# A change to a kernel

A Trainium2 kernel in Tile. Each change is traced through the code before it is run; then its result is given, and at the end why.

## The inputs

From the reference program:

~~~python
D_MODEL = 2048
BATCH = 1
SEQ = 256
DEPTH = 2
N_META = 16
MIX_WIDTH = D_MODEL
V_DIM = 128
QK_NOPE = 128
QK_ROPE = 64
QK_DIM = QK_NOPE + QK_ROPE
ATT_HEADS = (MIX_WIDTH // 2) // V_DIM
ATT_WIDTH = ATT_HEADS * V_DIM
Q_LORA = 512
KV_LORA = 256
HY_WIDTH = MIX_WIDTH - ATT_WIDTH
HY_ORDER = 2
SHORT_CONV = 3
FILT_EMB = 33
FILT_BANDS = (FILT_EMB - 1) // 2
FILT_ORDER = 64
DECAY_TARGET = 1e-2
FAST_DECAY_PCT = 0.3
SLOW_DECAY_PCT = 1.5
D_FF = -(-8 * D_MODEL // (3 * 256)) * 256
ROPE_THETA = 10000.0
Q_BLOCK = 128
EPS = 1e-6
IN_COLS = Q_LORA + KV_LORA + QK_ROPE + (HY_ORDER + 1) * HY_WIDTH
kernel_name = 'hybrid_mla_hyena_encoder'
_drawn_inputs = setup_inputs
def setup_inputs(seed: int = 0) -> dict:
    key = jax.random.key(seed)
    ks = jax.random.split(key, 32)
    def nrm(k, shape, scale):
        return jax.random.normal(k, shape, jnp.float32) * scale
    return {
        'x': nrm(ks[0], (BATCH, SEQ, D_MODEL), 1.0),
        'meta_tokens': nrm(ks[1], (N_META, D_MODEL), 1.0),
        'norm_mix_g': 1.0 + nrm(ks[2], (DEPTH, D_MODEL), 0.02),
        'w_in': nrm(ks[3], (DEPTH, D_MODEL, IN_COLS), D_MODEL ** -0.5),
        'q_lat_g': 1.0 + nrm(ks[4], (DEPTH, Q_LORA), 0.02),
        'kv_lat_g': 1.0 + nrm(ks[5], (DEPTH, KV_LORA), 0.02),
        'w_uq': nrm(ks[6], (DEPTH, Q_LORA, ATT_HEADS * QK_DIM), Q_LORA ** -0.5),
        'w_ukv': nrm(ks[7], (DEPTH, KV_LORA, ATT_HEADS * (QK_NOPE + V_DIM)), KV_LORA ** -0.5),
        'q_norm_g': 1.0 + nrm(ks[8], (DEPTH, QK_DIM), 0.02),
        'k_norm_g': 1.0 + nrm(ks[9], (DEPTH, QK_DIM), 0.02),
        'conv_w': nrm(ks[10], (DEPTH, SHORT_CONV, (HY_ORDER + 1) * HY_WIDTH), SHORT_CONV ** -0.5),
        'conv_b': nrm(ks[11], (DEPTH, (HY_ORDER + 1) * HY_WIDTH), 0.02),
        'filt_w1': nrm(ks[12], (DEPTH, FILT_EMB, FILT_ORDER), FILT_EMB ** -0.5),
        'filt_b1': nrm(ks[13], (DEPTH, FILT_ORDER), 0.1),
        'filt_freq1': 1.0 + nrm(ks[14], (DEPTH, FILT_ORDER), 0.1),
        'filt_w2': nrm(ks[15], (DEPTH, FILT_ORDER, FILT_ORDER), FILT_ORDER ** -0.5),
        'filt_b2': nrm(ks[16], (DEPTH, FILT_ORDER), 0.1),
        'filt_freq2': 1.0 + nrm(ks[17], (DEPTH, FILT_ORDER), 0.1),
        'filt_w3': nrm(ks[18], (DEPTH, FILT_ORDER, 2 * HY_WIDTH), FILT_ORDER ** -0.5),
        'hy_skip': nrm(ks[19], (DEPTH, HY_WIDTH), 1.0),
        'attn_out_g': 1.0 + nrm(ks[20], (DEPTH, ATT_WIDTH), 0.02),
        'hy_out_g': 1.0 + nrm(ks[21], (DEPTH, HY_WIDTH), 0.02),
        'w_out': nrm(ks[22], (DEPTH, MIX_WIDTH, D_MODEL), MIX_WIDTH ** -0.5),
        'norm_ffn_g': 1.0 + nrm(ks[23], (DEPTH, D_MODEL), 0.02),
        'w_gate': nrm(ks[24], (DEPTH, D_MODEL, D_FF), D_MODEL ** -0.5),
        'w_up': nrm(ks[25], (DEPTH, D_MODEL, D_FF), D_MODEL ** -0.5),
        'w_down': nrm(ks[26], (DEPTH, D_FF, D_MODEL), D_FF ** -0.5),
    }
def setup_inputs(seed=0):
    import zlib
    import numpy as np
    out = dict(_drawn_inputs(seed))
    spreads = {}
    factors = {'q_lat_g': 4.885,
     'q_norm_g': 5.168,
     'k_norm_g': 4.579,
     'attn_out_g': 3.438,
     'hy_out_g': 3.797,
     'norm_ffn_g': 3.564}
    for name, (base, spread) in spreads.items():
        noise = np.random.default_rng([zlib.crc32(name.encode()), seed]).standard_normal(out[name].shape)
        drawn = base * np.exp(spread * noise) if base else spread * noise
        out[name] = __import__('jax').numpy.asarray(drawn.astype(out[name].dtype))
    for name, factor in factors.items():
        out[name] = (out[name] * factor).astype(out[name].dtype)
    return out
~~~

## The kernel

This version passes the check below.

~~~python
import math
from contextlib import ExitStack
import concourse.bass as bass
import concourse.tile as tile
from concourse import mybir
from concourse.masks import make_identity
from concourse._compat import with_exitstack
F32 = mybir.dt.float32
F32R = mybir.dt.float32r
AF = mybir.ActivationFunctionType
ALU = mybir.AluOpType
AX = mybir.AxisListType
P = 128
T = 272
NM = 16
KT = 16
NL = 2
DFF_T = 44
FF_CHUNKS = ((0, 16), (16, 16), (32, 12))
HEADS = 8
EPS = 1e-6
SCALE = 192.0 ** -0.5
C_GM, C_GF, C_GQL, C_GKL = 0, 16, 32, 36
C_QN, C_QR, C_QRS, C_KN, C_KR, C_KRS = 38, 39, 40, 41, 42, 43
C_W0, C_W1, C_W2, C_CB = 44, 68, 92, 116
C_AG, C_HG = 140, 148
C_B1, C_F1, C_B2, C_F2 = 156, 157, 158, 159
C_T0 = 160
NP = 161
TS = 306
NR = 18
RAW_BUFS = 3
SPLIT_W = 512
SPLIT_BUFS = 6
HEAP = 112
GB = 3
CHAINS = ("dma", "hi", "lo")
PREP = 2
NEARLY = 2
QV = 3
SCHED = (
    dict(lat=1, nets=0, pair=(4, 4, 11, 11), tab=16, conv=(14, 15, 17, 18), gq=1, gp=2, gt=3, gl=1, gw=2, gm=1, gf=3, gk=2, gu=3, gy=2, uw=(1, 3), fe=1),
    dict(lat=0, nets=0, pair=(2, 6, 9, 11), tab=14, conv=(12, 17, 17, 22), gq=2, gp=2, gt=1, gl=1, gw=2, gm=1, gf=1, gk=2, gu=2, gy=2, uw=(1,), fe=1),
)
@with_exitstack
def tile_hybrid_encoder(ctx: ExitStack, tc: tile.TileContext, a: dict):
    nc = tc.nc
    PS = bass.MemoryType.PSUM
    cpool = ctx.enter_context(tc.tile_pool(name="cpool", bufs=1))
    heap = ctx.enter_context(tc.tile_pool(name="heap", bufs=HEAP))
    rawp = ctx.enter_context(tc.tile_pool(name="rawp", bufs=RAW_BUFS))
    hip = ctx.enter_context(tc.tile_pool(name="hip", bufs=SPLIT_BUFS))
    lop = ctx.enter_context(tc.tile_pool(name="lop", bufs=SPLIT_BUFS))
    smallp = ctx.enter_context(tc.tile_pool(name="smallp", bufs=24))
    remp = ctx.enter_context(tc.tile_pool(name="remp", bufs=4))
    psg = ctx.enter_context(tc.tile_pool(name="psg", bufs=GB, space=PS))
    psa = ctx.enter_context(tc.tile_pool(name="psa", bufs=8 - GB, space=PS))
    MM = nc.tensor.matmul
    TR = nc.tensor.transpose
    chains = {}
    def chain(key, bi):
        if key in CHAINS:
            if key in chains:
                tc.add_manual_dep(
                    bi.ins, chains[key],
                    mybir.DependencyInfo(mybir.DependencyClass.NoSync, mybir.DependencyReason.DATA),
                    reason="stream order")
            chains[key] = bi.ins.name
        return bi
    uid = [0]
    def nm(s):
        uid[0] += 1
        return f"{s}_{uid[0]}"
    def HT(name, dt=F32):
        return heap.tile([P, T], dt, tag="t1", name=nm(name))
    def SM(name):
        return smallp.tile([P, 1], F32, tag="s1", name=nm(name))
    def PG(name):
        return psg.tile([P, 512], F32, tag="g", name=nm(name))
    def PA(name):
        return psa.tile([P, 512], F32, tag="a", name=nm(name))
    ident = cpool.tile([P, P], F32, name="ident")
    make_identity(nc, ident)
    ones = cpool.tile([P, P], F32, name="ones")
    nc.gpsimd.memset(ones, 1.0)
    epsb = cpool.tile([P, 1], F32, name="epsb")
    nc.gpsimd.memset(epsb, EPS)
    par = cpool.tile([P, NL * NP], F32, name="par")
    nc.scalar.dma_start(out=par, in_=a["par"])
    cosT = cpool.tile([P, T], F32, name="cosT")
    sinT = cpool.tile([P, T], F32, name="sinT")
    def pc(l, c):
        return par[:, l * NP + c : l * NP + c + 1]
    hq = [cpool.tile([P, 4, T], F32, name=f"h{q}") for q in range(4)]
    h = [hq[m // 4][:, m % 4, :] for m in range(KT)]
    def split(hi, lo, src, g=None, chained=False, pool=False):
        if g is None:
            h_ = nc.scalar.copy(out=hi, in_=src)
            l_ = (nc.gpsimd if pool else nc.vector).tensor_tensor(
                out=lo, in0=src, in1=hi.bitcast(F32), op=ALU.subtract)
            if chained:
                chain("hi", h_)
                if not pool:
                    chain("lo", l_)
        else:
            nc.scalar.activation(hi, src, AF.Copy, scale=g)
            nc.vector.scalar_tensor_tensor(
                out=lo, in0=src, scalar=g, in1=hi.bitcast(F32), op0=ALU.mult, op1=ALU.subtract
            )
    def load(src, rows, width, name):
        t = HT(name)
        nc.sync.dma_start(out=t[:rows, :width], in_=src)
        return t
    def load_raw(src, ncols, name):
        raw = rawp.tile([P, 2048], F32, tag="raw", name=nm(name))
        chain("dma", nc.sync.dma_start(out=raw[:, :ncols], in_=src))
        return raw
    class Parts:
        def __init__(self, src, ncols, name, pool=()):
            self.tiles, self.name = [], name
            if src is None:
                return
            raw = load_raw(src, ncols, name)
            for c in range(0, ncols, SPLIT_W):
                self.more(raw, c, min(SPLIT_W, ncols - c), c // SPLIT_W in pool)
        def more(self, raw, c, w, pool=False):
            hi = hip.tile([P, SPLIT_W], F32R, tag="hi", name=nm(self.name + "h"))
            lo = lop.tile([P, SPLIT_W], F32R, tag="lo", name=nm(self.name + "l"))
            split(hi[:, :w], lo[:, :w], raw[:, c : c + w], chained=True, pool=pool)
            self.tiles.append((hi, lo))
        def at(self, c, n=P):
            hi, lo = self.tiles[c // SPLIT_W]
            o = c % SPLIT_W
            return hi[:, o : o + n], lo[:, o : o + n]
    def mm3(ps, lh, ll, rh, rl, first, last):
        MM(ps, lhsT=lh, rhs=rh, start=first, stop=False)
        MM(ps, lhsT=lh, rhs=rl, start=False, stop=False)
        MM(ps, lhsT=ll, rhs=rh, start=False, stop=last)
    def gemm_tile(ps, src, nk, xs, t0, name, pool=()):
        parts = Parts(src, nk * P, name, pool)
        for k in range(nk):
            wh, wl = parts.at(k * P)
            xh, xl = xs[k]
            mm3(ps[:, : T - t0], wh, wl, xh[:, t0:T], xl[:, t0:T], k == 0, k == nk - 1)
    def rstd(acc, n, t0, name, more=None):
        w = slice(t0, T)
        ps = PA(name + "s")
        MM(ps[:, : T - t0], lhsT=ones, rhs=acc[:, w], start=True, stop=more is None)
        if more is not None:
            MM(ps[:, : T - t0], lhsT=ones, rhs=more[:, w], start=False, stop=True)
        t = HT(name + "r")
        rsqrt(t, HT(name + "r0"), HT(name + "m"), ps[:, : T - t0], w, n)
        return t
    def rsqrt(t, r0, m, psw, w, n):
        nc.scalar.activation(t[:, w], psw, AF.Ln, bias=epsb[:, 0:1], scale=1.0 / n)
        nc.scalar.activation(r0[:, w], t[:, w], AF.Exp, scale=-0.5)
        nc.vector.tensor_scalar(out=m[:, w], in0=psw, scalar1=1.0 / n, scalar2=EPS,
                                op0=ALU.mult, op1=ALU.add)
        nc.scalar.activation(t[:, w], r0[:, w], AF.Square)
        nc.vector.scalar_tensor_tensor(out=t[:, w], in0=t[:, w], scalar=-0.5, in1=m[:, w],
                                       op0=ALU.mult, op1=ALU.mult)
        nc.vector.scalar_tensor_tensor(out=t[:, w], in0=t[:, w], scalar=1.5, in1=r0[:, w],
                                       op0=ALU.add, op1=ALU.mult)
    class Sum2:
        def __init__(self, name):
            self.acc = self.more = None
            self.name = name
        def add(self, src, t0=0, eng=None, pool_sq=False):
            w = slice(t0, T)
            sq = HT(self.name + "q")
            if pool_sq:
                nc.gpsimd.tensor_tensor(out=sq[:, w], in0=src, in1=src, op=ALU.mult)
            else:
                nc.scalar.activation(sq[:, w], src, AF.Square)
            if self.acc is None:
                self.acc = sq
            else:
                (eng or nc.gpsimd).tensor_tensor(out=self.acc[:, w], in0=self.acc[:, w], in1=sq[:, w], op=ALU.add)
    class Normed:
        def __init__(self, l, gcol, t0, name):
            self.l, self.gcol, self.t0, self.name = l, gcol, t0, name
            self.x = []
            self.sum = Sum2(name)
        def split(self, m):
            w = slice(self.t0, T)
            hi, lo = HT(self.name + "h", F32R), HT(self.name + "l", F32R)
            split(hi[:, w], lo[:, w], h[m][:, w], pc(self.l, self.gcol + m))
            self.x.append((hi, lo))
        def square(self, m):
            self.sum.add(h[m][:, self.t0 : T], self.t0)
        def add(self, m):
            self.split(m)
            self.square(m)
        def rstd(self):
            return rstd(self.sum.acc, 2048, self.t0, self.name, self.sum.more)
    TWO_PI = 2.0 * math.pi
    TP_HI = 6.28125
    TP_LO = TWO_PI - TP_HI
    MAGIC = 1.5 * 2.0 ** 23
    last_fn = [None]
    def ln_exp_tables():
        with tc.issue_after(last_fn[0].ins):
            nc.scalar.preload_act_table_set("natural_log_exp_and_others")
    fw = cpool.tile([64, NL * P], F32, name="fw")
    zT = cpool.tile([64, T], F32, name="zT")
    st = [[cpool.tile([P, TS], F32R, name=f"st{i}_{l}") for i in range(2)] for l in range(NL)]
    def sine(ps, l, cb, cf):
        x, k = HT("sx"), HT("sk")
        x, k = x[:64], k[:64]
        nc.vector.tensor_scalar(out=x, in0=ps, scalar1=pc(l, cb)[:64], scalar2=pc(l, cf)[:64],
                                op0=ALU.add, op1=ALU.mult)
        nc.vector.tensor_scalar(out=k, in0=x, scalar1=1.0 / TWO_PI, scalar2=MAGIC,
                                op0=ALU.mult, op1=ALU.add)
        nc.vector.tensor_scalar(out=k, in0=k, scalar1=MAGIC, scalar2=None, op0=ALU.subtract)
        nc.vector.scalar_tensor_tensor(out=x, in0=k, scalar=-TP_HI, in1=x, op0=ALU.mult, op1=ALU.add)
        nc.vector.scalar_tensor_tensor(out=x, in0=k, scalar=-TP_LO, in1=x, op0=ALU.mult, op1=ALU.add)
        nc.vector.tensor_scalar(out=x, in0=x, scalar1=3.1415925, scalar2=-3.1415925,
                                op0=ALU.min, op1=ALU.max)
        last_fn[0] = nc.scalar.activation(k, x, AF.Sin)
        return k
    def filter_nets():
        h1, h2 = [], []
        for l in range(NL):
            ps = PA("f1")
            MM(ps[:64, :T], lhsT=fw[:33, l * P : l * P + 64], rhs=zT[:33], start=True, stop=True)
            h1.append(sine(ps[:64, :T], l, C_B1, C_F1))
        yield
        for l in range(NL):
            ps = PA("f2")
            MM(ps[:64, :T], lhsT=fw[:64, l * P + 64 : (l + 1) * P], rhs=h1[l], start=True, stop=True)
            h2.append(sine(ps[:64, :T], l, C_B2, C_F2))
        ln_exp_tables()
        yield
        for l in range(NL):
            st1, st2 = st[l]
            nc.gpsimd.memset(st1.bitcast(F32), 0.0)
            nc.gpsimd.memset(st2.bitcast(F32), 0.0)
            for d, e, n in ((0, 0, 265), (265, 256, 9), (288, 265, 7), (297, 265, 7)):
                src, o = h2[l][:, e : e + n], slice(d, d + n)
                nc.scalar.copy(out=st1[:64, o], in_=src)
                nc.scalar.copy(out=st2[:64, o], in_=src)
                nc.vector.tensor_tensor(out=st1[64:, o], in0=src, in1=st1[:64, o].bitcast(F32), op=ALU.subtract)
        yield
    nx = Normed(0, C_GM, 0, "nm")
    pre = [PG("pre") for _ in range(3)]
    raws = [rawp.tile([P, 2048], F32, tag="raw", name=nm("first")) for _ in range(3)]
    for q in range(4):
        for m in ((0, 2), (2, 4)) if q == 0 else ((0, 4),):
            nc.sync.dma_start(out=hq[q][:, m[0] : m[1], :], in_=a["xT"][:, 4 * q + m[0] : 4 * q + m[1], :])
            if m[0] == 0:
                for b in range(3):
                    nc.sync.dma_start(out=raws[b][:, 512 * q : 512 * (q + 1)],
                                      in_=a["w_in"][0, b][:, 512 * q : 512 * (q + 1)])
    nc.scalar.preload_act_table_set("natural_log_exp_and_others")
    parts = [Parts(None, 0, "pre") for _ in range(3)]
    odd = Sum2("nm")
    for q in range(4):
        for m in range(4 * q, 4 * q + 4):
            nx.split(m)
        for b in range(3):
            parts[b].more(raws[b], 512 * q, 512, b == PREP)
        for m in range(4 * q, 4 * q + 4):
            if m % 2:
                odd.add(h[m], 0, nc.gpsimd, True)
            else:
                nx.sum.add(h[m], 0, nc.vector)
        for k in range(4 * q, 4 * q + 4):
            for b in range(3):
                wh, wl = parts[b].at(k * P)
                mm3(pre[b][:, :T], wh, wl, nx.x[k][0], nx.x[k][1], k == 0, k == KT - 1)
    nx.sum.more = odd.acc
    nc.scalar.dma_start(out=fw, in_=a["fw"])
    nc.scalar.dma_start(out=zT[:33], in_=a["zT"])
    nc.scalar.dma_start(out=cosT, in_=a["cosT"])
    nc.scalar.dma_start(out=sinT, in_=a["sinT"])
    CH = ((0, 128), (128, 240), (240, 272))
    def drive(fill, threads):
        live, todo = [], sorted(threads, key=lambda x: x[0])
        i = 0
        done = False
        while not done or live or todo:
            if not done:
                done = next(fill, "end") == "end"
            while todo and (todo[0][0] <= i or done):
                live.append(todo.pop(0)[1])
            live = [t for t in live if next(t, "end") != "end"]
            i += 1
    for l in range(NL):
        last = l == NL - 1
        sched = SCHED[l]
        def gap(key):
            for _ in range(sched[key]):
                yield
        q0 = NM if last else 0
        w = slice(q0, T)
        NT = T - q0
        qch = ((16, 144), (144, 272)) if last else ((16, 144), (144, 272), (0, 16))
        r1 = nx.rstd()
        xs = nx.x
        def w_in(b, t0, name):
            if l == 0 and b < 3:
                return pre[b]
            ps = (PA if l == 0 and b < 7 else PG)(name)
            gemm_tile(ps, a["w_in"][l, b], KT, xs, t0, name, sched["uw"] if name == "u" else ())
            return ps
        def latent(b0, n, t0, name, raws=None, s=None, pss=None):
            w = slice(t0, T)
            raws = [] if raws is None else raws
            s = s or Sum2(name)
            for i in range(n):
                ps = pss[i] if pss else w_in(b0 + i, t0, name)
                c = HT(name + "c")
                nc.vector.tensor_tensor(out=c[:, w], in0=ps[:, : T - t0], in1=r1[:, w], op=ALU.mult)
                s.add(c[:, w], t0)
                raws.append(c)
            return raws, s
        def latent_norm(raws, s, t0, gcol, width, name):
            w = slice(t0, T)
            r = rstd(s.acc, width, t0, name)
            out = []
            for i, c in enumerate(raws):
                nc.vector.scalar_tensor_tensor(out=c[:, w], in0=c[:, w], scalar=pc(l, gcol + i),
                                               in1=r[:, w], op0=ALU.mult, op1=ALU.mult)
                hi, lo = HT(name + "h", F32R), HT(name + "l", F32R)
                split(hi[:, w], lo[:, w], c[:, w])
                out.append((hi, lo))
            return out
        SW = ((0, 32), (32, 0), (64, 96), (96, 64))
        def rope_tables(cg, cgs):
            cg_, sg_ = HT("cg"), HT("sg")
            nc.gpsimd.tensor_scalar(out=cg_, in0=cosT, scalar1=pc(l, cg), scalar2=None, op0=ALU.mult)
            nc.gpsimd.tensor_scalar(out=sg_, in0=sinT, scalar1=pc(l, cgs), scalar2=None, op0=ALU.mult)
            return cg_, sg_
        def rope(src, tabs, t0):
            w = slice(t0, T)
            xsw, o = HT("rs"), HT("ro")
            for d, s in SW:
                nc.scalar.copy(out=xsw[d : d + 32, w], in_=src[s : s + 32])
            nc.vector.tensor_tensor(out=o[:, w], in0=src, in1=tabs[0][:, w], op=ALU.mult)
            nc.gpsimd.tensor_tensor(out=xsw[:, w], in0=xsw[:, w], in1=tabs[1][:, w], op=ALU.mult)
            nc.gpsimd.tensor_tensor(out=o[:, w], in0=o[:, w], in1=xsw[:, w], op=ALU.add)
            return o
        at = {}
        amix = [None] * HEADS
        sum_a = Sum2("sa")
        vs = [[None] * 4 for _ in CH]
        qps = [w_in(3 + i, q0, "ql") for i in range(NEARLY)] if l == 0 else []
        kvc, kvs = latent(0, 2, 0, "kv")
        kr = HT("kr")
        ps = w_in(2, 0, "kr")
        kvl = latent_norm(kvc, kvs, 0, C_GKL, 256, "kv")
        nc.vector.tensor_tensor(out=kr, in0=ps[:, :T], in1=r1, op=ALU.mult)
        qlc, qls = [], Sum2("ql")
        if qps:
            latent(3, NEARLY, q0, "ql", qlc, qls, qps)
        latent(3 + len(qps), QV - len(qps), q0, "ql", qlc, qls)
        parts = Parts(a["w_v"][l], 2048, "wv")
        for c, (c0, c1) in enumerate(CH):
            n = c1 - c0
            for half in range(2):
                ps = PA("v")
                for k in range(2):
                    wh, wl = parts.at(k * 1024 + half * 512, 512)
                    lh, ll = kvl[k][0][:, c0:c1], kvl[k][1][:, c0:c1]
                    MM(ps[:n], lhsT=lh, rhs=wh, start=k == 0, stop=False)
                    MM(ps[:n], lhsT=lh, rhs=wl, start=False, stop=False)
                    MM(ps[:n], lhsT=ll, rhs=wh, start=False, stop=k == 1)
                for j in range(2):
                    src = ps[:n, j * 256 : (j + 1) * 256]
                    hi = HT("vh", F32R)
                    nc.scalar.copy(out=hi[:n, :256], in_=src)
                    if c == 2:
                        nc.scalar.copy(out=hi[n : 2 * n, :256], in_=src)
                        lo = hi[2 * n : 3 * n]
                    else:
                        lo = HT("vl", F32R)
                    nc.vector.tensor_tensor(out=lo[:n, :256], in0=src, in1=hi[:n, :256].bitcast(F32), op=ALU.subtract)
                    vs[c][2 * half + j] = (hi, lo)
        latent(3 + QV, 4 - QV, q0, "ql", qlc, qls)
        def latents():
            at["qla"] = latent_norm(qlc, qls, q0, C_GQL, 512, "ql")
            ktab = rope_tables(C_KR, C_KRS)
            at["qtab"] = rope_tables(C_QR, C_QRS)
            krot = rope(kr, ktab, 0)
            khi, klo = HT("krh", F32R), HT("krl", F32R)
            split(khi, klo, krot)
            at["krot"] = (khi, klo)
            at["krsq"] = HT("krsq")
            nc.scalar.activation(at["krsq"], kr, AF.Square)
            yield
        def softmax(ps, n, rk, rq, name):
            mx, sm = SM("mx"), SM("sm")
            p = HT(name)
            nc.vector.tensor_tensor(out=p[:n], in0=ps[:n, :T], in1=rk[:n], op=ALU.mult)
            nc.vector.tensor_reduce(out=mx[:n], in_=p[:n], axis=AX.X, op=ALU.max)
            nc.vector.tensor_scalar(out=mx[:n], in0=mx[:n], scalar1=rq[1][:n], scalar2=None, op0=ALU.mult)
            nc.scalar.activation(p[:n], p[:n], AF.Exp, bias=mx[:n], scale=rq[0][:n], accum_out=sm[:n])
            nc.vector.reciprocal(out=sm[:n], in_=sm[:n])
            nc.vector.tensor_scalar(out=p[:n], in0=p[:n], scalar1=sm[:n], scalar2=None, op0=ALU.mult)
            return p
        def pair(pr):
            parts = Parts(a["w_qk"][l, pr], 2048, "wq")
            pst = []
            qla = at["qla"]
            for i in range(3):
                ps = PA("q")
                for k in range(4):
                    wh, wl = parts.at((i * 4 + k) * P)
                    mm3(ps[:, :NT], wh, wl, qla[k][0][:, w], qla[k][1][:, w], k == 0, k == 3)
                pst.append(ps[:, :NT])
            qrsq = HT("qrsq")
            def head_evict(ps, gcol, sqr, half, t0, name):
                w = slice(t0, T)
                hi, lo, sq = HT(name + "h", F32R), HT(name + "l", F32R), HT(name + "s")
                nc.scalar.activation(sq[:, w], ps, AF.Square)
                split(hi[:, w], lo[:, w], ps, pc(l, gcol))
                hs = slice(64 * half, 64 * half + 64)
                nc.gpsimd.tensor_tensor(out=sq[hs, w], in0=sq[hs, w], in1=sqr[hs, w], op=ALU.add)
                return hi, lo, sq
            nc.scalar.activation(qrsq[:, w], pst[2], AF.Square)
            qrot = rope(pst[2], at["qtab"], q0)
            qe = [head_evict(pst[j], C_QN, qrsq, j, q0, "qn") for j in range(2)]
            qr = []
            for j in range(2):
                hs = slice(64 * j, 64 * j + 64)
                oh = slice(64 - 64 * j, 128 - 64 * j)
                t = HT("qr", F32R)
                nc.scalar.copy(out=t[hs, w], in_=qrot[hs, w])
                nc.vector.tensor_tensor(out=t[oh, w], in0=qrot[hs, w], in1=t[hs, w].bitcast(F32), op=ALU.subtract)
                qr.append(t)
            ke = []
            for j in range(2):
                ps = PA("k")
                for k in range(2):
                    wh, wl = parts.at(1536 + (j * 2 + k) * P)
                    mm3(ps[:, :T], wh, wl, kvl[k][0], kvl[k][1], k == 0, k == 1)
                ke.append(head_evict(ps[:, :T], C_KN, at["krsq"], j, 0, "kn"))
            yield from gap("gq")
            nq = len(qch)
            rk = [rstd(ke[j][2], 192, 0, "kn") for j in range(2)]
            ps = PA("qn")
            for j in range(2):
                for c, (s0, s1) in enumerate(qch):
                    o = j * nq + c
                    s1 = max(s1, s0 + P)
                    MM(ps[:, o : o + 1], lhsT=qe[j][2][:, s0:s1], rhs=ones[:, :1], start=True, stop=True)
            rq, rqn = HT("rq"), HT("rqn")
            rsqrt(rq, HT("rqt"), HT("rqm"), ps[:, : 2 * nq], slice(0, 2 * nq), 192)
            nc.vector.tensor_scalar(out=rqn[:, : 2 * nq], in0=rq[:, : 2 * nq], scalar1=-SCALE, scalar2=None, op0=ALU.mult)
            nc.vector.tensor_scalar(out=rq[:, : 2 * nq], in0=rq[:, : 2 * nq], scalar1=SCALE, scalar2=None, op0=ALU.mult)
            yield from gap("gp")
            def scores(j):
                ps_ = []
                kh, kl = ke[j][:2]
                qh, ql = qe[j][:2]
                for c, (s0, s1) in enumerate(qch):
                    n = s1 - s0
                    o = j * nq + c
                    ps = PA("s")
                    pw = ps[:n, :T]
                    MM(pw, lhsT=qr[j][:, s0:s1], rhs=at["krot"][0], start=True, stop=False)
                    MM(pw, lhsT=qr[j][:, s0:s1], rhs=at["krot"][1], start=False, stop=False)
                    mm3(pw, qh[:, s0:s1], ql[:, s0:s1], kh, kl, False, True)
                    ps_.append(softmax(ps, n, rk[j], (rq[:, o : o + 1], rqn[:, o : o + 1]), "p"))
                return ps_
            def turn(p):
                pt = []
                for c, (c0, c1) in enumerate(CH):
                    n = c1 - c0
                    pp = PA("pt")
                    for (s0, s1), x in zip(qch, p):
                        TR(out=pp[:n, s0:s1], in_=x[: s1 - s0, c0:c1], identity=ident[: s1 - s0, : s1 - s0])
                    hi = HT("pth", F32R)
                    nc.scalar.copy(out=hi[:n, w], in_=pp[:n, w])
                    if c == 2:
                        nc.scalar.copy(out=hi[2 * n : 3 * n, w], in_=pp[:n, w])
                        lo = hi[n : 2 * n]
                    else:
                        lo = HT("ptl", F32R)
                    nc.vector.tensor_tensor(out=lo[:n, w], in0=pp[:n, w], in1=hi[:n, w].bitcast(F32), op=ALU.subtract)
                    pt.append((hi, lo))
                return pt
            def outp(j, pt):
                hd = 2 * pr + j
                po = PA("o")
                o = slice(j * P, (j + 1) * P)
                for c, (c0, c1) in enumerate(CH[:2]):
                    n = c1 - c0
                    mm3(po[:, :NT], vs[c][pr][0][:n, o], vs[c][pr][1][:n, o], pt[c][0][:n, w], pt[c][1][:n, w],
                        c == 0, False)
                MM(po[:, :NT], lhsT=vs[2][pr][0][:96, o], rhs=pt[2][0][:96, w], start=False, stop=True)
                hi, lo = HT("mh", F32R), HT("ml", F32R)
                sum_a.add(po[:, :NT], q0)
                split(hi[:, w], lo[:, w], po[:, :NT], pc(l, C_AG + hd))
                amix[hd] = (hi, lo)
            p0 = scores(0)
            yield
            t0_ = turn(p0)
            p1 = scores(1)
            yield
            outp(0, t0_)
            t1_ = turn(p1)
            yield
            outp(1, t1_)
            yield
        x0s = [None] * 8
        vvs = [None] * 8
        def stream_tile(j, b, t0):
            ps = w_in(b, t0, "u")
            w = slice(t0, T)
            u, c = HT("u"), HT("uc")
            nc.vector.tensor_tensor(out=u[:, w], in0=ps[:, : T - t0], in1=r1[:, w], op=ALU.mult)
            nc.scalar.activation(c[:, w], u[:, w], AF.Identity, scale=pc(l, C_W1 + j), bias=pc(l, C_CB + j))
            nc.vector.scalar_tensor_tensor(out=c[:, t0 + 1 : T], in0=u[:, t0 : T - 1], scalar=pc(l, C_W0 + j),
                                           in1=c[:, t0 + 1 : T], op0=ALU.mult, op1=ALU.add)
            nc.vector.scalar_tensor_tensor(out=c[:, t0 : T - 1], in0=u[:, t0 + 1 : T], scalar=pc(l, C_W2 + j),
                                           in1=c[:, t0 : T - 1], op0=ALU.mult, op1=ALU.add)
            return c
        def hyena_in():
            for i in range(8):
                x1 = stream_tile(8 + i, 7 + 2 * i, 0)
                yield
                v = stream_tile(16 + i, 8 + 2 * i, 0)
                nc.gpsimd.tensor_tensor(out=v, in0=v, in1=x1, op=ALU.mult)
                vvs[i] = v
                yield
            for i in range(8):
                x0s[i] = stream_tile(i, 23 + i, q0 - 2 if q0 else 0)
                yield
        sum_y = Sum2("sy")
        ymix = [None] * 8
        ft = {}
        def conv_tables():
            W = (256, 256, 256, 128)
            def loads(src, rows, widths, name):
                out, c = [], 0
                for wd in widths:
                    out.append((load(src[:rows, c : c + wd], rows, wd, name), wd))
                    c += wd
                return out
            def table(raws, name):
                out = []
                for raw, wd in raws:
                    hi, lo = HT(name + "h", F32R), HT(name + "l", F32R)
                    split(hi[:, :wd], lo[:, :wd], raw[:, :wd])
                    out.append((hi, lo))
                return out
            def rem_table(raws):
                out = []
                for raw, wd in raws:
                    t = HT("fr", F32R)
                    nc.scalar.copy(out=t[:96, :wd], in_=raw[:96, :wd])
                    nc.vector.tensor_tensor(out=t[64:96, :wd], in0=raw[64:96, :wd],
                                            in1=t[64:96, :wd].bitcast(F32), op=ALU.subtract)
                    out.append(t)
                return out
            r0 = loads(a["dft"], P, (256,) * 5, "ftw")
            yield from gap("gt")
            r1_ = loads(a["rdft"], 96, W, "frw")
            ft["main"] = table(r0, "ft")
            yield from gap("gt")
            r0 = loads(a["idft"], P, (T,) * 5, "itw")
            ft["rem"] = rem_table(r1_)
            yield from gap("gt")
            ft["inv"] = table(r0, "it")
            yield
        FT = {"R0": (((0, 0, 0),), (0, 0)), "R1": (((0, P, 1),), (0, P)),
              "I0": (((1, 0, 1),), (1, 0)), "I1": (((1, P, 0),), (1, P)),
              "PU": (((2, 0, 0), (2, P, 1)), (2, 0)),
              "PA": (((3, 0, 0), (3, P, 1)), (2, P)),
              "PB": (((4, 0, 0), (4, P, 1)), (3, 0))}
        def dft(ps, name, sig, first=True, last_=True):
            main, rem = sig
            blocks, (ri, ro) = FT[name]
            for x, (i, o, c) in enumerate(blocks):
                th, tl = ft["main"][i]
                sh, sl = main[c]
                mm3(ps, th[:, o : o + P], tl[:, o : o + P], sh[:, :256], sl[:, :256],
                    first and x == 0, False)
            MM(ps, lhsT=ft["rem"][ri][:96, ro : ro + P], rhs=rem[:96, :256], start=False, stop=last_)
        def rem_tile(name):
            t = HT(name, F32R)
            nc.gpsimd.memset(t.bitcast(F32)[:96, :256], 0.0)
            return t
        def rem_split(t, src, cs):
            nc.scalar.copy(out=t[0:NR, cs], in_=src)
            nc.scalar.copy(out=t[64 : 64 + NR, cs], in_=src)
            nc.vector.tensor_tensor(out=t[32 : 32 + NR, cs], in0=src, in1=t[0:NR, cs].bitcast(F32), op=ALU.subtract)
        def conv_group(g):
            st1, st2 = st[l]
            c0 = (g % 2) * 512
            wf, wb = (load(a["w3"][l, g // 2][:, c0 + d * 256 : c0 + (d + 1) * 256], P, 256, "w3") for d in range(2))
            dec = [load(a["dec"][g, c], P, 256, "dec") for c in range(2)]
            dec.append(load(a["dec"][g, 2][:50], 50, 256, "dec"))
            skip = load(a["skip"][l, g], NR, 256, "skip")
            yield from gap("gl")
            def parts_of(t, name):
                hi, lo = HT(name + "h", F32R), HT(name + "l", F32R)
                split(hi[:, :256], lo[:, :256], t[:, :256])
                return hi, lo
            w3 = []
            for op, x, y in ((ALU.add, wf, wb), (ALU.subtract, wb, wf)):
                t = HT("w3s")
                nc.gpsimd.tensor_tensor(out=t[:, :256], in0=x[:, :256], in1=y[:, :256], op=op)
                w3.append(t)
            yield from gap("gw")
            w3 = [parts_of(t, "w3") for t in w3]
            yield from gap("gm")
            def filt(c0, n):
                ps = PA("h")
                for x, (hi, lo) in enumerate(w3):
                    o = ps[:n, x * 256 : (x + 1) * 256]
                    MM(o, lhsT=st1[:, c0 : c0 + n], rhs=hi[:, :256], start=True, stop=False)
                    MM(o, lhsT=st2[:, c0 : c0 + n], rhs=lo[:, :256], start=False, stop=True)
                return ps
            fs = ([], [])
            for c in range(2):
                ps = filt(c * P, P)
                for x in range(2):
                    t = HT("fb")
                    nc.vector.tensor_tensor(out=t[:, :256], in0=ps[:, x * 256 : (x + 1) * 256],
                                            in1=dec[c][:, :256], op=ALU.mult)
                    fs[x].append(t)
            ps = filt(256, 50)
            q0_, q1_ = slice(0, NR), slice(32, 32 + NR)
            rs = []
            for x in range(2):
                t, u = HT("rt"), HT("ru")
                px = ps[:, x * 256 : (x + 1) * 256]
                nc.vector.tensor_tensor(out=t[q0_, :256], in0=px[q0_], in1=dec[2][q0_, :256], op=ALU.mult)
                if x == 0:
                    nc.vector.scalar_tensor_tensor(out=t[q0_, :256], in0=ps[q0_, 256:512], scalar=pc(l, C_T0)[q0_],
                                                   in1=t[q0_, :256], op0=ALU.mult, op1=ALU.add)
                    nc.gpsimd.tensor_tensor(out=t[q0_, :256], in0=t[q0_, :256], in1=skip[q0_, :256], op=ALU.add)
                nc.vector.tensor_tensor(out=u[q0_, :256], in0=px[q1_], in1=dec[2][q1_, :256], op=ALU.mult)
                nc.gpsimd.tensor_tensor(out=t[q0_, :256], in0=t[q0_, :256], in1=u[q0_, :256], op=ALU.add)
                rs.append(t)
            am, bm = [], []
            for lst, (d, r) in zip((am, bm), fs):
                for op in (ALU.add, ALU.subtract):
                    t = HT("av")
                    (nc.gpsimd if op == ALU.add else (nc.gpsimd if sched["fe"] else nc.vector)).tensor_tensor(out=t[:, :256], in0=d[:, :256], in1=r[:, :256], op=op)
                    lst.append(t)
            yield from gap("gf")
            am, bm = ([parts_of(t, "k") for t in x] for x in (am, bm))
            arem, brem = rem_tile("ar"), rem_tile("br")
            rem_split(arem, rs[0][q0_, :256], slice(0, 256))
            rem_split(brem, rs[1][q0_, :256], slice(0, 256))
            folded = []
            for i in range(2):
                vv = vvs[2 * g + i]
                f, r = HT("vf"), remp.tile([P, NR], F32, tag="r1", name=nm("vr"))
                for x, op in enumerate((ALU.add, ALU.subtract)):
                    nc.gpsimd.tensor_tensor(out=f[:, x * P : (x + 1) * P], in0=vv[:, 1 : P + 1],
                                            in1=vv[:, T - 1 : 143 : -1], op=op)
                    nc.gpsimd.tensor_tensor(out=r[:, 9 * x : 9 * x + 7], in0=vv[:, 129:136],
                                            in1=vv[:, 143:136:-1], op=op)
                    nc.gpsimd.tensor_copy(out=r[:, 9 * x + 7 : 9 * x + 9], in_=vv[:, 136::-136])
                folded.append((f, r))
            yield from gap("gk")
            A, B = (am, arem), (bm, brem)
            ker = {}
            for names in (("R0", "I0"), ("R1", "I1"), ("P",)):
                ps = PA("K" + names[0])
                for x, name in enumerate(names):
                    o = ps[:, x * 256 : (x + 1) * 256]
                    if name == "P":
                        dft(o, "PA", A, True, False)
                        dft(o, "PB", B, False, True)
                    else:
                        dft(o, name, B if x else A)
                for x, name in enumerate(names):
                    t = HT("K" + name)
                    nc.scalar.copy(out=t[:, :256], in_=ps[:, x * 256 : (x + 1) * 256])
                    ker[name] = t
            um = [(HT("uh", F32R), HT("ul", F32R)) for _ in range(2)]
            urem = rem_tile("ur")
            for i in range(2):
                f, r = folded[i]
                pp = PA("vt")
                for c in range(2):
                    TR(out=pp[:, c * P : (c + 1) * P], in_=f[:, c * P : (c + 1) * P], identity=ident)
                TR(out=pp[:NR, 2 * P : 3 * P], in_=r, identity=ident)
                cs = slice(i * P, (i + 1) * P)
                sg = [(um[c][0][:, cs], um[c][1][:, cs], pp[:, c * P : (c + 1) * P]) for c in range(2)]
                sg.append((urem[0:NR, cs], urem[32 : 32 + NR, cs], pp[:NR, 2 * P : 3 * P]))
                for hi, lo, src in sg:
                    nc.scalar.copy(out=hi, in_=src)
                nc.scalar.copy(out=urem[64 : 64 + NR, cs], in_=sg[2][2])
                for hi, lo, src in sg:
                    nc.vector.tensor_tensor(out=lo, in0=src, in1=hi.bitcast(F32), op=ALU.subtract)
            U = (um, urem)
            yield from gap("gu")
            ys = []
            def ysplit(y):
                hi, lo = HT("yh", F32R), HT("yl", F32R)
                split(hi[:, :256], lo[:, :256], y[:, :256])
                ys.append((hi, lo))
            for j in range(2):
                pu = PA("Ur")
                pr_, pi_ = pu[:, :256], pu[:, 256:]
                dft(pr_, f"R{j}", U)
                dft(pi_, f"I{j}", U)
                kre, kim = ker[f"R{j}"], ker[f"I{j}"]
                t = [HT("yp") for _ in range(4)]
                for tt, u_, k_ in ((t[0], pr_, kre), (t[1], pi_, kim), (t[2], pi_, kre), (t[3], pr_, kim)):
                    nc.vector.tensor_tensor(out=tt[:, :256], in0=u_[:, :256], in1=k_[:, :256], op=ALU.mult)
                nc.gpsimd.tensor_tensor(out=t[0][:, :256], in0=t[0][:, :256], in1=t[1][:, :256], op=ALU.add)
                nc.gpsimd.tensor_tensor(out=t[2][:, :256], in0=t[2][:, :256], in1=t[3][:, :256], op=ALU.subtract)
                ysplit(t[0])
                ysplit(t[2])
            pu = PA("Up")
            dft(pu[:, :256], "PU", U)
            t = HT("yp")
            nc.vector.tensor_tensor(out=t[:, :256], in0=pu[:, :256], in1=ker["P"][:, :256], op=ALU.mult)
            ysplit(t)
            yield from gap("gy")
            for i in range(2):
                m = 2 * g + i
                cs = slice(i * P, (i + 1) * P)
                po = PA("cv")
                for s in range(5):
                    it = ft["inv"][s]
                    mm3(po[:, :NT], ys[s][0][:, cs], ys[s][1][:, cs], it[0][:, w], it[1][:, w], s == 0, s == 4)
                y = HT("y")
                nc.vector.tensor_tensor(out=y[:, w], in0=po[:, :NT], in1=x0s[m][:, w], op=ALU.mult)
                sum_y.add(y[:, w], q0)
                hi, lo = HT("mh", F32R), HT("ml", F32R)
                split(hi[:, w], lo[:, w], y[:, w], pc(l, C_HG + m))
                ymix[m] = (hi, lo)
            yield
        def add_res(m, ps, r):
            psw = ps[:, :NT]
            nc.vector.tensor_tensor(out=psw, in0=psw, in1=r[:, w], op=ALU.mult)
            nc.vector.tensor_tensor(out=h[m][:, w], in0=h[m][:, w], in1=psw, op=ALU.add)
        def fill():
            yield from hyena_in()
            r_a = rstd(sum_a.acc, 1024, q0, "ra")
            for m in range(KT):
                ps = PG("wo")
                gemm_tile(ps, a["w_out"][l, 0, m], 8, amix, q0, "wo")
                add_res(m, ps, r_a)
                yield
        threads = [(sched["lat"], latents())] + [(t0, pair(p)) for p, t0 in enumerate(sched["pair"])]
        if not last:
            threads.append((sched["nets"], filter_nets()))
        threads.append((sched["tab"], conv_tables()))
        threads += [(t0, conv_group(g)) for g, t0 in enumerate(sched["conv"])]
        drive(fill(), threads)
        r_y = rstd(sum_y.acc, 1024, q0, "ry")
        nf = Normed(l, C_GF, q0, "nf")
        for m in range(KT):
            ps = (PA if m % 2 else PG)("wo")
            gemm_tile(ps, a["w_out"][l, 1, m], 8, ymix, q0, "wo")
            add_res(m, ps, r_y)
            nf.add(m)
        r2 = nf.rstd()
        xf = nf.x
        acts = {}
        def gate_up(c):
            f0, fn = FF_CHUNKS[c]
            for f in range(f0, f0 + fn):
                pg = PG("fg")
                gemm_tile(pg, a["w_gate"][l, f], KT, xf, q0, "wg")
                pu = PG("fu")
                gemm_tile(pu, a["w_up"][l, f], KT, xf, q0, "wu")
                t, u = HT("gt"), HT("up")
                nc.vector.tensor_tensor(out=t[:, w], in0=pg[:, :NT], in1=r2[:, w], op=ALU.mult)
                last_fn[0] = nc.scalar.activation(t[:, w], t[:, w], AF.Silu)
                nc.vector.tensor_tensor(out=u[:, w], in0=pu[:, :NT], in1=r2[:, w], op=ALU.mult)
                nc.gpsimd.tensor_tensor(out=t[:, w], in0=t[:, w], in1=u[:, w], op=ALU.mult)
                hi, lo = HT("ah", F32R), HT("al", F32R)
                split(hi[:, w], lo[:, w], t[:, w])
                acts[f] = (hi, lo)
        nx = None if last else Normed(l + 1, C_GM, 0, "nm")
        def down(c, final):
            f0, fn = FF_CHUNKS[c]
            for m in range(KT):
                ps = PG("fd")
                gemm_tile(ps, a["w_down"][l, m][:, f0 * P : (f0 + fn) * P], fn,
                          [acts[f] for f in range(f0, f0 + fn)], q0, "wd")
                nc.vector.tensor_tensor(out=h[m][:, w], in0=h[m][:, w], in1=ps[:, :NT], op=ALU.add)
                if final:
                    if last:
                        nc.sync.dma_start(out=a["out"][m], in_=h[m][:, w])
                    else:
                        nx.add(m)
        nch = len(FF_CHUNKS)
        gate_up(0)
        for c in range(1, nch):
            gate_up(c)
            down(c - 1, False)
        if not last:
            ln_exp_tables()
        down(nch - 1, True)
def host_layout(inp):
    import numpy as np
    f = np.float32
    g = {k: np.asarray(v) for k, v in inp.items()}
    o = {}
    h0 = np.concatenate([g["meta_tokens"], g["x"][0]], axis=0)
    o["xT"] = np.ascontiguousarray(h0.T.reshape(KT, P, T).transpose(1, 0, 2))
    def blocks(w, nk):
        k, m = w.shape
        return np.ascontiguousarray(
            w.reshape(nk, P, m // P, P).transpose(2, 1, 0, 3).reshape(m // P, P, nk * P))
    hy = 832
    cols = [np.arange(512, 640), np.arange(640, 768), np.tile(np.arange(768, 832), 2)]
    cols += [np.arange(i * P, (i + 1) * P) for i in range(4)]
    for i in range(8):
        cols.append(hy + 1024 + i * P + np.arange(P))
        cols.append(hy + 2048 + i * P + np.arange(P))
    for i in range(8):
        cols.append(hy + i * P + np.arange(P))
    cols = np.concatenate(cols)
    o["w_in"] = np.stack([blocks(g["w_in"][l][:, cols], KT) for l in range(NL)])
    wq, wv = [], []
    for l in range(NL):
        prs = []
        kv = g["w_ukv"][l].reshape(256, HEADS, 256)
        for pr in range(4):
            h0_, h1_ = 2 * pr * 192, (2 * pr + 1) * 192
            c = np.concatenate([h0_ + np.arange(128), h1_ + np.arange(128),
                                h0_ + 128 + np.arange(64), h1_ + 128 + np.arange(64)])
            b = blocks(g["w_uq"][l][:, c], 4)
            kb = blocks(np.ascontiguousarray(kv[:, 2 * pr : 2 * pr + 2, :128]).reshape(256, 256), 2)
            prs.append(np.concatenate([b.transpose(1, 0, 2).reshape(P, 1536),
                                       kb.transpose(1, 0, 2).reshape(P, 512)], axis=1))
        wq.append(np.stack(prs))
        v = np.ascontiguousarray(kv[:, :, 128:]).reshape(2, P, 1024)
        wv.append(v.transpose(1, 0, 2).reshape(P, 2048))
    o["w_qk"], o["w_v"] = (np.ascontiguousarray(np.stack(x)) for x in (wq, wv))
    o["w_out"] = np.stack([np.stack([blocks(g["w_out"][l][:1024], 8), blocks(g["w_out"][l][1024:], 8)])
                           for l in range(NL)])
    o["w_gate"] = np.stack([blocks(g["w_gate"][l], KT) for l in range(NL)])
    o["w_up"] = np.stack([blocks(g["w_up"][l], KT) for l in range(NL)])
    o["w_down"] = np.stack([blocks(g["w_down"][l], DFF_T) for l in range(NL)])
    par = np.zeros((P, NL, NP), f)
    fw = np.zeros((64, NL, P), f)
    w3 = np.zeros((NL, 2, P, 1024), f)
    for l in range(NL):
        q = par[:, l]
        def put(c, v):
            v = v.reshape(-1, P).T
            q[:, c : c + v.shape[1]] = v
        def dup(v):
            return np.tile(v, 2)
        put(C_GM, g["norm_mix_g"][l])
        put(C_GF, g["norm_ffn_g"][l])
        put(C_GQL, g["q_lat_g"][l])
        put(C_GKL, g["kv_lat_g"][l])
        for nme, cn, cr, cs in (("q_norm_g", C_QN, C_QR, C_QRS), ("k_norm_g", C_KN, C_KR, C_KRS)):
            v = g[nme][l]
            put(cn, v[:128])
            put(cr, dup(v[128:]))
            put(cs, dup(np.roll(v[128:], 32)))
        for i, c in enumerate((C_W0, C_W1, C_W2)):
            put(c, g["conv_w"][l, i])
        put(C_CB, g["conv_b"][l])
        put(C_AG, g["attn_out_g"][l])
        put(C_HG, g["hy_out_g"][l])
        put(C_B1, dup(g["filt_b1"][l]))
        put(C_F1, dup(g["filt_freq1"][l]))
        put(C_B2, dup(g["filt_b2"][l]))
        put(C_F2, dup(g["filt_freq2"][l]))
        fw[:33, l, :64] = g["filt_w1"][l]
        fw[:, l, 64:] = g["filt_w2"][l]
        w = g["filt_w3"][l].reshape(64, 2, 4, 256).transpose(2, 0, 1, 3).reshape(2, 2, 64, 512)
        w = w.transpose(0, 2, 1, 3).reshape(2, 64, 1024)
        w3[l, :, :64] = w
        w3[l, :, 64:] = w
        q[[8, 17], C_T0] = -0.5
    o["par"] = par.reshape(P, NL * NP)
    o["fw"] = fw.reshape(64, NL * P)
    o["w3"] = w3
    skip = np.zeros((NL, 4, NR, 256), f)
    skip[:, :, 8] = skip[:, :, 17] = g["hy_skip"].reshape(NL, 4, 256)
    o["skip"] = skip
    pos = np.arange(T, dtype=f)
    inv = (f(10000.0) ** (-np.arange(0, 64, 2, dtype=f) / f(64))).astype(f)
    ang = pos[:, None] * inv[None, :]
    ang = np.concatenate([ang, ang], axis=1)
    sgn = np.concatenate([-np.ones(32, f), np.ones(32, f)])
    o["cosT"] = np.ascontiguousarray(np.tile(np.cos(ang).T, (2, 1))).astype(f)
    o["sinT"] = np.ascontiguousarray(np.tile((np.sin(ang) * sgn).T, (2, 1))).astype(f)
    t = np.linspace(0.0, 1.0, T, dtype=f)[:, None]
    wpos = (f(2.0 * math.pi) * np.arange(T, dtype=f) / f(T)).astype(f)
    freqs = np.linspace(1e-4, 15, 16, dtype=f)
    za = wpos[:, None] * freqs[None, :]
    up, rem, back = np.arange(1, 129), np.r_[129:137, 0], np.arange(143, 136, -1)
    down = T - up
    z = np.concatenate([t, np.cos(za), -np.sin(za)], axis=1).T
    o["zT"] = np.ascontiguousarray(z[:, np.r_[up, down, rem, back]]).astype(f)
    deltas = np.abs(np.linspace(math.log(1e-2) / 1.5, math.log(1e-2) / 0.3, 1024, dtype=f))
    decay = np.exp(-t * deltas[None, :]).astype(f)
    dec = np.zeros((3, P, 1024), f)
    dec[0], dec[1] = decay[up], decay[down]
    dec[2, 0:9] = dec[2, 9:18] = decay[rem]
    dec[2, [8, 17]] *= f(0.5)
    dec[2, 32:39], dec[2, 41:48] = decay[back], -decay[back]
    o["dec"] = np.ascontiguousarray(dec.reshape(3, P, 4, 256).transpose(2, 0, 1, 3))
    n = 2 * T
    tt = np.arange(T)[:, None]
    fr = np.arange(T + 1)[None, :]
    an = 2 * np.pi * ((tt * fr) % n) / n
    C, S = np.cos(an), np.sin(an)
    S[:, 0] = 0.0
    S[:, T] = 0.0
    ev, od = np.arange(0, 256, 2), np.arange(1, 256, 2)
    even = np.arange(256, T + 1) % 2 == 0
    def blocks_of(rows):
        c, s_ = C[rows], S[rows]
        z = np.zeros((len(rows), P))
        top = [[c[:, ev], z], [z, c[:, od]], [z, s_[:, ev]], [s_[:, od], z]]
        c, s_ = c[:, 256:], s_[:, 256:]
        for lay in ("RIIR", "RR  ", "  II"):
            pair = []
            for d in range(2):
                b = np.zeros((len(rows), P))
                for x, kind in enumerate(lay):
                    if kind == "R":
                        b[:, 32 * x : 32 * x + 17] = c * (even if d == 0 else ~even)
                    elif kind == "I":
                        b[:, 32 * x : 32 * x + 17] = s_ * (~even if d == 0 else even)
                pair.append(b)
            top.append(pair)
        return top
    m = blocks_of(up)
    o["dft"] = np.concatenate([m[0][0], m[1][1], m[2][1], m[3][0]] + [x for p in m[4:] for x in p],
                              axis=1).astype(f)
    m = blocks_of(rem)
    rd = np.zeros((P, 7 * P), f)
    for x, (bs, bd) in enumerate(m):
        bd[7] = 0.0
        for off in (0, 32, 64):
            rd[off : off + 9, x * P : (x + 1) * P] = bs
            rd[off + 9 : off + 18, x * P : (x + 1) * P] = bd
    o["rdft"] = rd
    cf = np.full(T + 1, 2.0)
    cf[0] = cf[T] = 1.0
    WC = (C * cf / n).T
    WS = (S * cf / n).T
    idft = np.zeros((P, 5, T), f)
    for j, fs in enumerate((ev, od)):
        idft[:, 2 * j] = WC[fs]
        idft[:, 2 * j + 1] = WS[fs]
    for off, src in ((0, WC), (32, WS), (64, WC), (96, -WS)):
        idft[off : off + 17, 4] = src[256:]
    o["idft"] = idft.reshape(P, 5 * T)
    return o
def kernel(**inputs):
    import numpy as _np
    import concourse.bacc as _bacc
    import concourse.tile as _tile
    from concourse import mybir as _mybir
    from concourse.bass_utils import run_bass_kernel_spmd as _run
    arrays = host_layout(inputs)
    nc = _bacc.Bacc("TRN2", target_bir_lowering=False, num_devices=1)
    aps = {}
    for name, arr in arrays.items():
        aps[name] = nc.dram_tensor(name, arr.shape, _mybir.dt.from_np(arr.dtype), kind="ExternalInput").ap()
    aps["out"] = nc.dram_tensor("out", (KT, P, 256), _mybir.dt.float32, kind="ExternalOutput").ap()
    with _tile.TileContext(nc, schedule_with_timeline_sim=True) as tc:
        tile_hybrid_encoder(tc, aps)
    r = _run(nc, [arrays], core_ids=[0])
    y = _np.asarray(r.results[0]["out"])
    return _np.ascontiguousarray(y.reshape(2048, 256).T)[None]
~~~

## The check

Each version is built for the chip and then run in the instruction-level simulator with its race detector on. The run must end, and the outputs must be finite and agree with the reference within bounds. A version can fail by a data race, a semaphore race, a deadlock, NaN or inf, wrong values, a read of memory that it has not written, or a refusal by the build. The simulator fills memory that was never written with NaN and refuses most reads of bytes that still belong to an earlier tile. Tile gives a tile its slot at its first write; tiles of one tag take their slots in the order in which the code first writes them, while other ready work may be reordered; a deadlock over slots is found when the kernel is built. The race detector takes semaphore waits and drains, with what follows from them, as order. Queue order serves between TensorE's matmuls and transposes, except in the row-tile case below; on another engine it does not order a compute instruction's write after an earlier compute instruction's read, whatever the distance. It also counts as data races, when nothing orders them, two engines on one PSUM bank and 32-partition quadrant, reads included; two matmuls from different row tiles of one tiling mode into one bank and quadrant; and two Pool instructions in which different Q7 cores both read or both write the same 16 partitions, the cores being counted from each operand's start partition. A wait on an engine's compute instruction covers its earlier compute instructions. Most reads of SBUF or PSUM bytes last written under another tensor's name are refused, padding included.

## Change 1, to the kernel above

~~~diff
--- before.py
+++ after.py
@@ -16,7 +16,7 @@
 KT = 16
 NL = 2
 DFF_T = 44
-FF_CHUNKS = ((0, 16), (16, 16), (32, 12))
+FF_CHUNKS = ((0, 11), (11, 11), (22, 11), (33, 11))
 HEADS = 8
 EPS = 1e-6
 SCALE = 192.0 ** -0.5
@@ -30,17 +30,17 @@
 TS = 306
 NR = 18
 RAW_BUFS = 3
-SPLIT_W = 512
-SPLIT_BUFS = 6
-HEAP = 112
+SPLIT_W = 1024
+SPLIT_BUFS = 5
+HEAP = 104
 GB = 3
 CHAINS = ("dma", "hi", "lo")
 PREP = 2
 NEARLY = 2
 QV = 3
 SCHED = (
-    dict(lat=1, nets=0, pair=(4, 4, 11, 11), tab=16, conv=(14, 15, 17, 18), gq=1, gp=2, gt=3, gl=1, gw=2, gm=1, gf=3, gk=2, gu=3, gy=2, uw=(1, 3), fe=1),
-    dict(lat=0, nets=0, pair=(2, 6, 9, 11), tab=14, conv=(12, 17, 17, 22), gq=2, gp=2, gt=1, gl=1, gw=2, gm=1, gf=1, gk=2, gu=2, gy=2, uw=(1,), fe=1),
+    dict(lat=1, nets=0, pair=(4, 4, 11, 11), tab=16, conv=(14, 15, 17, 18), gq=1, gp=2, gt=3, gl=1, gw=2, gm=1, gf=3, gk=2, gu=3, gy=2, uw=(1,), fe=1),
+    dict(lat=0, nets=0, pair=(2, 6, 9, 11), tab=14, conv=(12, 17, 17, 22), gq=2, gp=2, gt=1, gl=1, gw=2, gm=1, gf=1, gk=2, gu=2, gy=2, uw=(), fe=1),
 )
 @with_exitstack
 def tile_hybrid_encoder(ctx: ExitStack, tc: tile.TileContext, a: dict):
@@ -124,10 +124,13 @@
             for c in range(0, ncols, SPLIT_W):
                 self.more(raw, c, min(SPLIT_W, ncols - c), c // SPLIT_W in pool)
         def more(self, raw, c, w, pool=False):
-            hi = hip.tile([P, SPLIT_W], F32R, tag="hi", name=nm(self.name + "h"))
-            lo = lop.tile([P, SPLIT_W], F32R, tag="lo", name=nm(self.name + "l"))
-            split(hi[:, :w], lo[:, :w], raw[:, c : c + w], chained=True, pool=pool)
-            self.tiles.append((hi, lo))
+            o = c % SPLIT_W
+            if o == 0:
+                hi = hip.tile([P, SPLIT_W], F32R, tag="hi", name=nm(self.name + "h"))
+                lo = lop.tile([P, SPLIT_W], F32R, tag="lo", name=nm(self.name + "l"))
+                self.tiles.append((hi, lo))
+            hi, lo = self.tiles[-1]
+            split(hi[:, o : o + w], lo[:, o : o + w], raw[:, c : c + w], chained=True, pool=pool)
         def at(self, c, n=P):
             hi, lo = self.tiles[c // SPLIT_W]
             o = c % SPLIT_W
~~~

### Trace

**Step 1. The diff.**
- `FF_CHUNKS`: three chunks become four of 11. Touches `acts`, the `w_down` slices and the `gate_up`/`down` loop.
- `SPLIT_W` 512 to 1024 and `SPLIT_BUFS` 6 to 5: tags "hi" and "lo", 4096 bytes a slot.
- `HEAP` 112 to 104: tag "t1", which backs every `HT` tile.
- `uw` becomes (1,) and (): which parts of "u" weights have their low half made on Pool.
- `more`: a tile is created only at `o == 0`, and later calls fill its other columns.

**Step 2. Chunks.** (0,11), (11,11), (22,11), (33,11) cover 44. `down` loads 1408 columns, split as 1024 and 384. `at(10*128)` is tile 1, offset 256, inside 384. Live acts peak at 22+22 tiles with 32 in `xf`: 76 plus temporaries, below 104.

**Step 3. Is every byte read from `hi`/`lo` written first?** In the preamble q=0 creates three tiles and writes columns 0:512; q=1 has o=512 and writes 512:1024 of `self.tiles[-1]`; q=2 creates tiles again. The matmuls of trip q read only what that trip wrote. `w_v` reads `k*1024 + half*512`, tile k, offset 0 or 512. All written under the same name.

**Step 4. Five slots for six preamble tiles?** At q=2 the third new tile needs an old slot. The old tiles end with the q=1 matmuls, earlier in the code and independent of it. The slot comes free.

**Step 5. Pool halves.** Index 1 now means columns 1024:2048; Pool reads `raw` and `hi` in SBUF, both legal. Layer 1 passes an empty tuple. Arithmetic is unchanged.

**Step 6. SBUF bytes per partition.** cpool: 512+512+32+1288+1088+1088+17408+1024+1088+4896 = 28936. Heap 104*1088 = 113152. Raw 24576. hi and lo 2*5*4096 = 40960. Small and rem, padded to 32 bytes a slot, 768+384. Total 208776, about 120 more with padding, against about 208 KiB usable (the Trainium skill's SBUF page). It fits.

**Step 7. Do 104 heap slots carry the mixer of layer 0?** Long-lived tiles at step 4: `xs` 32, `r1` 1, `kvl` 4, `vs` 20, `qla` 8, `qtab` 2, `krot` 2, `krsq` 1 = 70. Two pairs hold 14 each. At step 7 the v tile of `stream_tile` has 70+4+28+2 = 104: exactly full. Step 21 asks for 105 (`u`, `c` of x0s[5]). The GEMMs of x0s[6] and x0s[7] need only "g" banks, three of them, so they can run ahead and end the life of the 32 `xs` tiles. That one is relieved by reordering.

**Step 8. Layer 1, threads at step 19.** `conv=(12, 17, 17, 22)`, `pair=(2, 6, 9, 11)`, `tab=14`, `gt=1`, `gq=gp=2`.
- Fill: steps 0 to 15 make `vvs`; 16 to 19 make x0s[0..3].
- Pair 3: starts at 11, `scores(0)` at 15, last `outp` at 18. All `vs` are dead after it.
- Tables: main at 15, rem at 16, inv at 17: 10+4+10 = 24 tiles.
- conv 0: loads 12, sums 13, parts 15, filters 16, folds 17, kernels and transposes 19.
- conv 1 and 2: loads 17, sums 18, next work at 20.

**Step 9. Live count in code order at the end of step 19.** `xs` and `r1` 33; `vvs` 8-2 = 6; `x0s` 4; `amix` and its sum 17; tables 24; conv 0: five `ker`, four `um`, one `urem` = 10; conv 1: two "w3s", three `dec`, one `skip` = 6; conv 2: 6. Sum 106. The old 112 holds this, the new 104 does not.

**Step 10. Earlier tight spots in layer 1.** Step 10 wants 105; the `scores` matmuls of pair 1 need only "a" banks and free five tiles. Step 13 wants 105; the `outp` of pair 1 frees ten. Step 17 wants 114; `outp` of pair 3 frees ten, and the matmuls of "KR0", "KR1" and "KP" fit the five "a" banks beside `po` and free `am`, `bm` and their remainders. All can proceed.

**Step 11. Can step 19 be relieved the same way?** The last first writes there are the two "ul" tiles, in `tensor_tensor(out=lo, ...)`. With both folded tiles already transposed and dead, 104 slots are held before the first "ul", so it waits. Candidates that need no heap slot:
- x0s[4], [5], [6] can fill the three "g" banks, but each bank is freed only by its `u`, a later "t1" tile. x0s[7] lacks a bank, so `xs` stays alive.
- conv 1 and 2 next write `parts_of` tiles, also later "t1" tiles; `dec` and `skip` wait behind them.
- conv 0's `dft` of `U` needs the "ul" data, so `ker` and `um` stay.
- `amix` is read by "wo" GEMMs, behind x0s[7] in the "g" order. The `rstd` that reads `sum_a` takes an "a" bank behind conv 1's `filt`, which needs the blocked parts.
- The tables and `vvs` are needed by later convolution stages.

No holder can finish without a tile that comes after "ul". The wait is circular.

**Step 12. Was the old value able to pass here?** At 112, step 20 adds x0s[4] and net four part tiles, reaching 111 with a peak of 112. At step 21 only x0s[5], [6], [7] remain, which fit three "g" banks, so `xs` can be released. The count agrees with the passing constant.

**Step 13. Weighing.** Chunks, indexing, coverage, Pool halves and space close. The heap cut leaves layer 1 two slots short at step 19, with no independent work that returns any. The forecast is a slot deadlock found at build; the remaining doubt is a miscounted tile life.

Verdict before the run: it deadlocks (chance of passing: 14 in 100).

### Result

The version deadlocked.

~~~text
DeadlockException: Deadlock detected!
Tile vr_3409_19301 (needed by I-19303, InstTensorTensor from kernel.py::659) is waiting for a slot of tag 'r1' of pool 'remp' (bufs=4); all of that tag's slots are held by vr_3242_18615, vr_3244_18623, vr_3256_18657, vr_3258_18665.
Tile ul_3141_18196 (needed by I-18209, InstTensorTensor from kernel.py::694) is waiting for a slot of tag 't1' of pool 'heap' (bufs=104); all of that tag's slots are held by KI0_3134_18163, KI1_3137_18176, KP_3139_18193, KR0_3133_18161, KR1_3136_18174, dec_3098_17979, dec_3099_17981, dec_3100_17983, dec_3104_17991, dec_3105_17993, dec_3106_17995, fr_3048_17800, fr_3049_17803, fr_3050_17806, fr_3051_17809, fth_2990_17596, fth_2992_17600, fth_2994_17604, fth_2996_17608, fth_2998_17612, ftl_2991_17597, ftl_2993_17601, ftl_2995_17605, ftl_2997_17609, ftl_2999_17613, ith_3086_17955, ith_3088_17959, [cut]
Tile u_3265_18684 (needed by I-18695, InstMatmult from kernel.py::139) is waiting for a slot of tag 'g' of pool 'psg' (bufs=3); all of that tag's slots are held by u_3147_18223, u_3163_18304, u_3223_18523.
Tile wo_3456_19554 (needed by I-19555, InstDMACopy from kernel.py::116) is waiting for a slot of tag 'raw' of pool 'rawp' (bufs=3); all of that tag's slots are held by wo_3395_19242, wo_
  line 966, in kernel: with _tile.TileContext(nc, schedule_with_timeline_sim=True) as tc:
~~~

## Trying a fix

Steps 9 to 11 found this: `HEAP = 104` leaves ul_3141_18196 waiting in 't1' (bufs=104; holders cut), while u_3265_18684 waits for 'g' (bufs=3), keeping `xs` alive. A repair must supply the 112 slots of step 12; `SPLIT_BUFS` pays for their bytes.

~~~diff
--- before.py
+++ after.py
@@ -32,6 +32,6 @@
 RAW_BUFS = 3
 SPLIT_W = 1024
-SPLIT_BUFS = 5
-HEAP = 104
+SPLIT_BUFS = 4
+HEAP = 112
 GB = 3
 CHAINS = ("dma", "hi", "lo")
~~~

With 112 slots the mixer has the room in which the first kernel passed; 107 would fit beside five split slots but not hold step 20. The total becomes 28936+121856+24576+32768+1152 = 209288, plus padding, below about 208 KiB. Four split slots hold two full 2048-column weights, and the preamble's second trio reuses slots freed by trip 1's matmuls. The remaining doubt is a fault that the build stop hid. Chance of passing: 90 in 100.

The patched version passed the check.

The pass confirms that 112 heap slots and four split slots build and run in the simulator; nothing was run on a chip. It cures the fault, but gives up the heap cut and one "hi" and one "lo" slot. "A repair must supply the 112 slots" and the rejection of 107 are false by recount. Step 20 does count 111 in code order, but with 107 slots one is left beside the 106 of step 19: x0s[4]'s `u` takes it and frees a "g" bank, so x0s[7]'s GEMM can run and `xs` can end. Of the preamble's second trio only two tiles reuse slots of the first; the other takes the unused fourth slot.

## Why change 1 failed

The stated check gives the rule: tiles of one tag get their slots in code order, each at its first write. Later `u` tiles therefore queue behind the first "ul", even where their banks are ready. Until the cut, 112 slots protected these lines: the 106 tiles of step 19 fitted, and x0s[4]'s `u` could follow, which opens the way to the last x0 GEMM and to the 32 `xs` slots.

On a chip. The build stops while the instructions are being ordered, so no program exists and nothing reaches a chip.

The trace in hindsight. Steps 9 and 11 decided it: the sum recounts to 106, two above 104, and the circle that step 11 follows is borne out by the message.

Step 11's list of runnable work leaves out the `remp` tiles of the later convolution groups, but these return no heap slot.

Step 6 recounts to 208776 bytes. The patched version adds eight heap slots (8704 bytes) and drops one split slot of each kind (8192 bytes), which gives 209288 before padding, below about 208 KiB.

The result closes the doubt in step 13 about a miscounted tile life. The reliefs in steps 7 and 10 are consistent with a build that got as far as step 19; they were not run separately.

To carry over. When a change cuts the slots of a tag shared by interleaved threads, count the live tiles in code order at each thread step. Where the count exceeds the slots, check whether any holder can finish without a later tile of that tag, counting the PSUM banks that such work needs.
